# A change to a kernel

A Trainium2 kernel in raw Bass. Each change is traced through the code before it is run; then its result is given, and at the end why.

## The inputs

From the reference program:

~~~python
D_MODEL = 1024
BATCH = 1
SEQ = 512
DEPTH = 1
GLA_HEADS = 4
GLA_DK = D_MODEL // 8
GLA_DV = D_MODEL // 4
GLA_GATE_RANK = 16
GLA_TAU = 16.0
GLA_CHUNK = 64
GLA_K_WIDTH = GLA_HEADS * GLA_DK
GLA_V_WIDTH = GLA_HEADS * GLA_DV
ATT_GROUPS = ((128, 1), (512, 4), (2048, 16))
ATT_HEADS_PER_GROUP = 8
ATT_HEAD_DIM = 64
ATT_BLOCK = 128
ROT_DIM = ATT_HEAD_DIM // 4
ROPE_THETA = 500000.0
ATT_QKV_WIDTH = len(ATT_GROUPS) * ATT_HEADS_PER_GROUP * ATT_HEAD_DIM
ATT_OUT_WIDTH = ATT_HEADS_PER_GROUP * ATT_HEAD_DIM
IN_SPLIT_SIZES = (GLA_K_WIDTH, GLA_K_WIDTH, GLA_V_WIDTH, GLA_V_WIDTH, GLA_GATE_RANK,
                  ATT_QKV_WIDTH, ATT_QKV_WIDTH, ATT_QKV_WIDTH, D_MODEL, D_MODEL)
IN_WIDTH = sum(IN_SPLIT_SIZES)
N_EXPERTS = 32
TOP_K = 4
EXPERT_FF = D_MODEL
SWIGLU_LIMIT = 7.0
SWIGLU_ALPHA = 1.702
MOE_BLOCK = 128
EPS = 1e-5
kernel_name = 'hybrid_gla_dilated_attn_moe'
_drawn_inputs = setup_inputs
def setup_inputs(seed: int = 0) -> dict:
    key = jax.random.key(seed)
    ks = jax.random.split(key, 17)
    def nrm(k, shape, scale):
        return jax.random.normal(k, shape, jnp.float32) * scale
    return {
        'x': nrm(ks[0], (BATCH, SEQ, D_MODEL), 1.0),
        'norm_mix_g': 1.0 + nrm(ks[1], (DEPTH, D_MODEL), 0.02),
        'w_in': nrm(ks[2], (DEPTH, D_MODEL, IN_WIDTH), D_MODEL ** -0.5),
        'gla_gate_up': nrm(ks[3], (DEPTH, GLA_GATE_RANK, GLA_K_WIDTH), GLA_GATE_RANK ** -0.5),
        'gla_gate_bias': nrm(ks[4], (DEPTH, GLA_K_WIDTH), 0.1),
        'gla_norm_g': 1.0 + nrm(ks[5], (DEPTH, GLA_DV), 0.02),
        'w_branch_gla': nrm(ks[6], (DEPTH, GLA_V_WIDTH, D_MODEL), GLA_V_WIDTH ** -0.5),
        'w_branch_att': nrm(ks[7], (DEPTH, ATT_OUT_WIDTH, D_MODEL), ATT_OUT_WIDTH ** -0.5),
        'w_mix_out': nrm(ks[8], (DEPTH, D_MODEL, D_MODEL), D_MODEL ** -0.5),
        'norm_ffn_g': 1.0 + nrm(ks[9], (DEPTH, D_MODEL), 0.02),
        'router_w': nrm(ks[10], (DEPTH, D_MODEL, N_EXPERTS), D_MODEL ** -0.5),
        'router_b': nrm(ks[11], (DEPTH, N_EXPERTS), 0.01),
        'expert_w_gate_up': nrm(ks[12], (DEPTH, N_EXPERTS, D_MODEL, 2 * EXPERT_FF), D_MODEL ** -0.5),
        'expert_b_gate_up': nrm(ks[13], (DEPTH, N_EXPERTS, 2 * EXPERT_FF), 0.01),
        'expert_w_down': nrm(ks[14], (DEPTH, N_EXPERTS, EXPERT_FF, D_MODEL), EXPERT_FF ** -0.5),
        'expert_b_down': nrm(ks[15], (DEPTH, N_EXPERTS, D_MODEL), 0.01),
        'norm_final_g': 1.0 + nrm(ks[16], (D_MODEL,), 0.02),
    }
def setup_inputs(seed=0):
    import zlib
    import numpy as np
    out = dict(_drawn_inputs(seed))
    spreads = {}
    factors = {'expert_b_gate_up': 8.0, 'expert_b_down': 8.0, 'norm_final_g': 2.859}
    for name, (base, spread) in spreads.items():
        noise = np.random.default_rng([zlib.crc32(name.encode()), seed]).standard_normal(out[name].shape)
        drawn = base * np.exp(spread * noise) if base else spread * noise
        out[name] = jnp.asarray(drawn.astype(out[name].dtype))
    for name, factor in factors.items():
        out[name] = (out[name] * factor).astype(out[name].dtype)
    return out
~~~

## The kernel

This version passes the check below. Parts that the changes do not touch are left out, as marked.

~~~python
import math
from contextlib import ExitStack, contextmanager
import numpy as np
import concourse.bass as bass
from concourse import mybir
F32 = mybir.dt.float32
F32R = mybir.dt.float32r
I32 = mybir.dt.int32
U32 = mybir.dt.uint32
ALU = mybir.AluOpType
ACT = mybir.ActivationFunctionType
AX = mybir.AxisListType
P = 128
SEQ, D_MODEL = 512, 1024
NB = SEQ // P
KT = D_MODEL // P
HALF_KT = KT // 2
COLS = 512
GLA_HEADS, GLA_DK, GLA_DV, GLA_CHUNK, GLA_RANK = 4, 128, 256, 64, 16
# ... lines 20 to 22 left out
ATT_GROUPS = ((128, 1), (512, 4), (2048, 16))
ATT_HEADS, HEAD_DIM, ROT_DIM, ROPE_THETA = 8, 64, 16, 500000.0
RES = 4
# ... lines 26 to 28 left out
QUARTER = P // RES
# ... lines 30 to 34 left out
COL_GLR = COL_GR + GLA_V_WIDTH
COL_AQ = COL_GLR + GLA_RANK
COL_AV = COL_AQ + 2 * ATT_QKV
COL_GATE = COL_AV + ATT_QKV
N_EXPERTS, TOP_K, FF = 32, 4, D_MODEL
FIRST_SLOTS = 96
MOST_FURTHER = SEQ * TOP_K // (FIRST_SLOTS + 1)
SWIGLU_LIMIT, SWIGLU_ALPHA = 7.0, 1.702
EPS = 1e-5
def shape_constants():
    c = {}
    c["identity"] = np.eye(P, dtype=np.float32)
    half = ROT_DIM // 2
# ... lines 48 to 54 stand in the diff
    even, odd = own - own % 2, np.where(own % 2 == 1, own, np.maximum(own - 1, 1))
    k0 = (P * np.stack([even, odd], axis=1)[:, :, None] + t[None, None, :]).reshape(P, 2 * P)[None]
    window = ATT_GROUPS[0][0]
    ok0 = (q - k0 >= 0) & (q - k0 <= window)
    lag = np.broadcast_to(t[:, None] - t[None, :], (RES, P, P))
    ok1 = lag >= 0
    ok2 = (lag >= 0) & (lag % (ATT_GROUPS[2][1] // RES) == 0)
    ok = np.concatenate([ok0, ok1, ok2], axis=2)
    c["att_mask"] = np.where(ok, 0.0, MASKED).astype(np.float32)
    i = np.arange(P)
    same = (i[:, None] // GLA_CHUNK) == (i[None, :] // GLA_CHUNK)
    c["gla_mask"] = np.where((i[:, None] <= i[None, :]) & same, np.finfo(np.float32).max, 0).astype(np.float32)
# ... lines 67 to 83 left out
        self.engine, self.semaphore, self.at, self.n = engine, semaphore, 0, 0
# ... lines 85 to 89 left out
        self.before = self.at + self.n
        self.at, self.n = self.before + i * per_iteration, 0
    def leave(self, iterations, per_iteration):
        assert self.n == per_iteration, (self.n, per_iteration)
        self.at, self.n = self.before + iterations * per_iteration, 0
class Kernel:
    def __init__(self, nc, t):
        self.nc, self.t, self.groups = nc, t, 0
    def sem(self, name):
        handle = self.nc.alloc_semaphore(name=name)
        if self.stage_sems is not None:
            self.stage_sems.append(handle)
        return handle
# ... lines 103 to 110 left out
    def sb(self, stack, name, shape, dt=F32):
        return stack.enter_context(self.nc.sbuf_tensor(name, shape, dt))
    def build(self):
        nc = self.nc
        with ExitStack() as top:
# ... lines 116 to 118 left out
            self.chain_sem = {e: self.sem(f"chain_{e}") for e in ("pe", "act", "dve", "pool", "sp")}
            self.chain = {}
            self.loaded = [self.sem(f"chunk_loaded{c}") for c in range(2)]
            self.hi_done = [self.sem(f"chunk_hi_done{c}") for c in range(2)]
            self.lo_done = [self.sem(f"chunk_lo_done{c}") for c in range(2)]
            self.chunk_used = self.sem("chunk0_used")
            self.bank_full = [self.sem(f"bank_full{b}") for b in range(NB)]
            self.bank_free = [self.sem(f"bank_free{b}") for b in range(NB)]
# ... lines 127 to 133 left out
            self.table = nc.dram_tensor("slots_of_experts", [(P + 1) * N_EXPERTS, 2], F32).ap()
            self.bias_table = nc.dram_tensor("biases_hi_lo", [N_EXPERTS, 4, 2, COLS], F32).ap()
            self.yg_away = nc.dram_tensor("y_glaT_away", [P, KT * SEQ], F32).ap()
            self.yg_stored, self.yg_back = self.sem("y_gla_stored"), self.sem("y_gla_back")
# ... lines 138 to 141 left out
            with ExitStack() as late:
# ... lines 143 to 147 left out
                with ExitStack() as moe:
                    self.bias_split = self.sb(moe, "bias_hi_lo", [P, 2, COLS], F32R)
                    self.bias_rows = [self.sb(moe, f"bias_rows{u}", [P, COLS]) for u in range(2)]
                    self.bias_in = [self.sem(f"bias_rows_in{u}") for u in range(2)]
# ... lines 152 to 155 left out
                    self.chunk_loaded = [self.sem(f"expert_chunk_loaded{j}") for j in range(self.RING)]
# ... lines 157 to 187 left out
        self.low = self.sb(stack, "att_window0_low_then_y_att_split", [P, KT, SEQ], F32R)
# ... lines 189 to 203 left out
        self.raw = [self.sb(stack, f"chunk{c}", [P, HALF_KT, COLS]) for c in range(2)]
        self.whi = [self.sb(stack, f"chunk_hi{c}", [P, HALF_KT, COLS], F32R) for c in range(2)]
        self.wlo = [self.sb(stack, f"chunk_lo{c}", [P, HALF_KT, COLS], F32R) for c in range(2)]
    def load_group(self, sp, g, source):
        for c in range(2):
            sp.wait_ge(self.lo_done[c], g)
            sp.dma_start(self.raw[c][:], source(c)).then_inc(self.loaded[c], 16)
    def split_hi(self, act, g, c):
        act.wait_ge(self.loaded[c], g * 16 + 16)
        act.wait_ge(self.bank_full[NB - 1] if c else self.chunk_used, g)
        act.copy(self.whi[c][:], self.raw[c][:]).then_inc(self.hi_done[c], 1)
    def split_lo(self, dve, g, c):
        dve.wait_ge(self.hi_done[c], g + 1)
        dve.tensor_tensor(self.wlo[c][:], self.raw[c][:], self.whi[c][:].bitcast(F32),
                          ALU.subtract).then_inc(self.lo_done[c], 1)
    def multiply_group(self, pe, g, tokens, weights_stay=False, lhs=None, between=None, ready=None):
        for c in range(2):
            pe.wait_ge(self.lo_done[c], g + 1)
            if ready:
                ready(c)
            for b in range(NB):
                if c == 0:
                    pe.wait_ge(self.bank_free[b], g)
                last = self.multiply_block(pe, c, b, self.bank[b], tokens, weights_stay, lhs)
                if c == 1:
                    last.then_inc(self.bank_full[b], 1)
            if c == 0:
                last.then_inc(self.chunk_used, 1)
                if between:
                    between()
    def multiply_block(self, pe, c, b, bank, tokens, weights_stay=False, lhs=None):
        x_hi, x_lo = lhs or (self.x_hi, self.x_lo)
        for kk in range(HALF_KT):
            k = HALF_KT * c + kk
            hi, lo = self.whi[c], self.wlo[c]
# ... lines 239 to 247 left out
    def w_in_chunk(self, col):
        def source(c):
            return self.t["w_in"][0, c * HALF_KT * P:(c + 1) * HALF_KT * P, bass.ds(col, COLS)].rearrange(
                "(k p) n -> p k n", p=P)
        return source
    @staticmethod
    def block_of(b):
# ... lines 255 to 258 left out
    def run_groups(self, kind, engine, base, n, source=None, tokens=None, weights_stay=False, lhs=None,
                   evacuate=None, next_split=False):
        def step(i, last):
            g = base + i
            if kind == "load":
                self.load_group(engine, g, lambda c: source(i)(c))
            elif kind == "multiply":
                self.multiply_group(engine, g, tokens, weights_stay, lhs)
            else:
                split = self.split_hi if kind == "hi" else self.split_lo
                more = next_split or not last
                if more:
                    split(engine, g + 1, 0)
                if evacuate:
                    for b in range(NB):
                        engine.wait_ge(self.bank_full[b], g + 1)
                        evacuate(i, b).then_inc(self.bank_free[b], 1)
                if more:
                    split(engine, g + 1, 1)
        start, n = n if isinstance(n, tuple) else (0, n)
        if kind in ("load", "multiply"):
            with engine.Fori(start, n) as i:
                step(i, False)
        else:
            if n - start > 1:
                with engine.Fori(start, n - 1) as i:
                    step(i, False)
            step(n - 1, True)
    def gla(self, stack):
        nc, t = self.nc, self.t
        H, L = GLA_HEADS, SEQ
        qk = self.sb(stack, "gla_qkT", [P, 2, H, L])
# ... lines 291 to 299 left out
    def gla_stage(self, stack, qk, v, sg, b_sum, mask, kdT, decay):
        nc, t = self.nc, self.t
        H, L = GLA_HEADS, SEQ
        GROUPS_QK, GROUPS_V, GROUPS_R = 2 * GLA_K_WIDTH // COLS, GLA_V_WIDTH // COLS, GLA_V_WIDTH // COLS
        base = self.groups
        base_r, base_v = base + GROUPS_QK, base + GROUPS_QK + GROUPS_R
        self.groups = base_att = base_v + GROUPS_V
        C, STEPS, LAST_UPDATE = GLA_CHUNK, 2 * NB, N_CHUNKS - 1
# ... lines 308 to 330 left out
        scaled, turned, xh_done, xl_done = (self.sem(n) for n in ("x_scaled", "x_turned", "xh_done", "xl_done"))
# ... lines 332 to 337 left out
        at = self.sb(stack, "products_masked", [P, 3, 2, P])
# ... lines 339 to 355 left out
        place = lambda d: divmod(d, 2)
# ... lines 357 to 364 left out
        with nc.Block() as block:
            @block.sync
            def _(sp):
                for b in range(NB):
                    sp.dma_start(x[:, b, :], t["x"][0, b * P:(b + 1) * P, :]).then_inc(x_in[b], 16)
                self.load_group(sp, base, self.w_in_chunk(COL_GQ))
                sp.dma_start(w_lr[:], t["w_in"][0, :, COL_GLR:COL_GLR + P].rearrange("(k p) n -> p k n", p=P)
                             ).then_inc(lr_in, 16)
                self.load_group(sp, base + 1, self.w_in_chunk(COL_GK))
                sp.wait_ge(lr_cleared, 2)
                for n in range(4):
                    sp.dma_start(up[n * QUARTER:n * QUARTER + GLA_RANK, :], t["gla_gate_up"][0]).then_inc(up_in, 16)
                sp.dma_start(bias[:], t["gla_gate_bias"][0].rearrange("(h p) -> p h", p=P),
                             allow_slow_non_contiguous=True).then_inc(small_in, 16)
                sp.dma_start(keep[:], t["scan_keep"]).then_inc(small_in, 16)
                sp.dma_start(g_row[:], t["gla_norm_g"][0:1, :].partition_broadcast(P).rearrange("p a n -> p (a n)")).then_inc(small_in, 16)
                for j in range(2):
                    sp.dma_start(mask[:, j, :], t["gla_mask"]).then_inc(mask_in, 16)
                for first, col, n in ((base_r, COL_GR, GROUPS_R), (base_v, COL_GV, GROUPS_V)):
                    with sp.Fori(0, n) as i:
                        self.load_group(sp, first + i, lambda c: self.w_in_chunk(col + COLS * i)(c))
                self.load_group(sp, base_att, self.w_in_chunk(COL_AQ))
                self.load_group(sp, base_att + 1, self.w_in_chunk(COL_AQ + COLS))
            @block.gpsimd
            def _(pool):
                link = self.link("pool", pool)
                link(pool.memset(minus_half[:], -0.5))
                pool.memset(up[:], 0.0).then_inc(lr_cleared, 1)
                pool.memset(w_lr_split[:].bitcast(F32), 0.0).then_inc(lr_cleared, 1)
                for b in range(NB):
                    pool.wait_ge(mean_done, b + 1)
                    pool.tensor_tensor(rs[:, b:b + 1], ss[:, b:b + 1], minus_half[:], ALU.pow).then_inc(powed, 1)
                pool.memset(at[:], 0.0).then_inc(S["cleared"], 1)
                for d in range(STEPS):
                    pool.wait_ge(S["y_means"], d + 1)
                    pool.tensor_tensor(y_rs[:, d, :], y_ss[:, d, :], minus_half[:, 0:1].to_broadcast([P, 2]),
                                       ALU.pow).then_inc(S["y_powed"], 1)
            @block.tensor
            def _(pe):
                def front(d):
# ... lines 405 to 408 left out
                    else:
                        pe.wait_ge(self.bank_free[0], base_att)
# ... lines 411 to 416 left out
                    else:
                        pe.wait_ge(self.bank_free[1], base_att)
# ... lines 419 to 422 left out
                    last.then_inc(S["products"], 1)
                def updates(d):
# ... lines 425 to 428 left out
                    else:
                        pe.wait_ge(self.bank_free[2], base_att)
                        pe.wait_ge(self.bank_free[3], base_att)
# ... lines 432 to 437 left out
                def inside_chunks(d):
# ... lines 439 to 442 left out
                    for j in range(2):
                        if n:
                            pe.matmul(o_of(d, j), at[:, d % 3, j, :], v[:, n, values(2 * pair + j)], start=(j == 0), stop=False)
                        else:
                            for c in range(2):
                                rows = slice(c * C, (c + 1) * C)
# ... lines 449 to 468 left out
                def last_turns():
# ... lines 470 to 472 left out
                for i in range(2 * NB):
# ... lines 474 to 480 left out
                    last.then_inc(turned, 1)
                pe.wait_ge(xl_done, 2 * NB)
                self.run_groups("multiply", pe, base, GROUPS_QK, weights_stay=True)
# ... lines 484 to 489 left out
                self.run_groups("multiply", pe, base_r, 1, tokens=self.block_of)
# ... lines 491 to 495 left out
                self.run_groups("multiply", pe, base_r + 1, GROUPS_R + GROUPS_V - 1, tokens=self.block_of)
# ... lines 497 to 507 left out
                    if d >= 2:
                        turn_y(d - 2)
                    from_states(d)
# ... lines 511 to 517 stand in the diff
                act.dma_start(g, t["norm_mix_g"][0:1, :].partition_broadcast(P).rearrange("p a n -> p (a n)")).then_inc(g_in, 16)
                act.dma_start(self.ident[:], t["identity"]).then_inc(ident_in, 16)
                def square(b):
                    act.wait_ge(x_in[b], 16)
# ... lines 522 to 526 left out
                for b in range(NB):
                    if b + 2 < NB:
                        square(b + 2)
                    for i in (2 * b, 2 * b + 1):
                        act.wait_ge(turned, i + 1)
                        act.copy(part_of(self.x_hi, i), bank_of(i)).then_inc(xh_done, 1)
# ... lines 533 to 536 left out
                act.copy(w_lr_split[:, :, 0:3, 0:GLA_RANK], w_rank.unsqueeze(2).to_broadcast([P, KT, 3, GLA_RANK])).then_inc(lr_hi, 1)
                self.run_groups("hi", act, base, GROUPS_QK, next_split=True,
                                evacuate=lambda i, b: act.copy(qk[:, i, b, :] if isinstance(i, int) else
# ... lines 540 to 542 left out
                act.copy(lrT[:], self.bank[4]).then_inc(lr_out, 1)
                act.wait_ge(up_in, 64)
                act.copy(up_split[:], up[:]).then_inc(up_hi, 1)
                self.run_groups("hi", act, base_r, GROUPS_R, next_split=True,
                                evacuate=lambda i, b: act.activation(sg[:, b, bass.ds(i * COLS, COLS)],
# ... lines 548 to 559 left out
                for i in range(GROUPS_V):
# ... lines 561 to 563 left out
                    for b in range(NB):
                        act.wait_ge(self.bank_full[b], base_v + i + 1)
                        act.copy(v[:, b, i * COLS:(i + 1) * COLS], self.bank[b]).then_inc(self.bank_free[b], 1)
                    if i + 1 < GROUPS_V:
                        self.split_hi(act, base_v + i + 1, 1)
                def kd_out(d):
# ... lines 570 to 572 left out
                    act.copy(kd[:, d % 2, :, :].rearrange("p j n -> p (j n)"), kd_bank[:, 0:2 * P]).then_inc(S["kd_out"], 1)
# ... lines 574 to 599 left out
            def _(dve):
                link = self.link("dve", dve)
                def mean(b):
                    dve.wait_ge(squared, b + 1)
                    dve.tensor_scalar(ss[:, b:b + 1], ss[:, b:b + 1], 1.0 / D_MODEL, EPS, ALU.mult,
                                      ALU.add).then_inc(mean_done, 1)
# ... lines 606 to 638 left out
                for h in range(H):
                    dve.wait_ge(z_full, h + 1)
                    dve.tensor_scalar(z[:, h, :], self.bank[4 + h], bias[:, h:h + 1], None,
                                      ALU.add).then_inc(z_out, 1)
                def decays(h):
                    dve.wait_ge(grown, h + 1)
                    dve.wait_ge(self.bank_free[h], base + 1)
# ... lines 646 to 649 left out
                    dve.wait_ge(self.bank_free[h], base + 2)
                    dve.tensor_tensor(kdT[:, h, :], qk[:, 1, h, :], kdT[:, h, :], ALU.mult).then_inc(kd_done, 1)
                    dve.wait_ge(shrunk, h + 1)
                    dve.wait_ge(kd_done, h + 1)
                    dve.tensor_tensor(qk[:, 1, h, :], qk[:, 1, h, :], shrink[:, h, :], ALU.mult).then_inc(decays_done, 1)
                def gate_rows(i):
                    for b in range(NB):
                        dve.wait_ge(self.bank_free[b], base_r + i + 1)
# ... lines 658 to 679 left out
                def mask_products(d):
                    dve.wait_ge(S["products"], d + 1)
# ... lines 682 to 685 left out
                def states(d, i):
# ... lines 687 to 691 left out
                    for j in range(2):
# ... lines 693 to 696 left out
                        else:
                            dve.wait_ge(S["state_done"], states_until(d) + 1 + j if i else states_until(d - 1))
                            dve.scalar_tensor_tensor(out=new, in0=state[c % 3][:, h, :], scalar=decay[:, h, c:c + 1],
                                                     in1=u_of(c, j), op0=ALU.mult, op1=ALU.add).then_inc(S["state_done"], 1)
                def mean_squares(d):
                    dve.wait_ge(S["y_squared"], 2 * d + 2)
                    dve.tensor_scalar(y_ss[:, d, :], y_ss[:, d, :], 1.0 / GLA_DV, EPS, ALU.mult,
                                      ALU.add).then_inc(S["y_means"], 1)
# ... lines 705 to 734 left out
                self.split_lo(dve, base_att + 1, 0)
    def attention(self, stack):
        G = len(ATT_GROUPS)
        q = self.back
        k = self.sb(stack, "att_kT", [P, (G - 1) * HALF_KT, SEQ])
        near = [self.sb(stack, f"att_{x}T_window0", [P, HALF_KT, SEQ]) for x in ("q", "k")]
        v = self.sb(stack, "att_v", [P, G, NB, ATT_OUT])
        mask = self.sb(stack, "att_mask_sb", [P, 2, ATT_KEYS])
        with self.stage() as s:
            self.attention_stage(s, q, k, near, v, mask)
    def attention_stage(self, stack, q, k, near, v, mask):
        nc, t = self.nc, self.t
# ... lines 747 to 756 stand in the diff
        BUFS, T_BUFS = 4, 4
# ... lines 758 to 767 stand in the diff
        S = {n: self.sem("att_" + n) for n in ("scores", "max_done", "exp_done", "inverted", "probs_done", "probs_turned",
                                               "probsT", "pv_done", "pair_out")}
        mask_in = [self.sem(f"att_mask_in{i}") for i in range(2)]
        SCALE = HEAD_DIM ** -0.5
        scores = lambda m: self.bank[4 + m % BUFS]
        flat = lambda ap: ap.rearrange("p a n -> p (a n)")
        half = lambda h: slice(h * HEAD_DIM, (h + 1) * HEAD_DIM)
# ... lines 775 to 781 stand in the diff
                with sp.Fori(2, 3 * G + 1) as i:
                    self.load_group(sp, base + i, lambda c: self.w_in_chunk(COL_AQ + COLS * i)(c))
                for r in range(2, RES):
                    sp.wait_ge(S["max_done"], HEADS * (r - 1))
                    sp.dma_start(mask[:, r % 2, :], t["att_mask"][r]).then_inc(mask_in[r % 2], 16)
                for c in range(2):
                    sp.wait_ge(self.lo_done[c], base_gate + 1)
                    sp.dma_start(self.raw[c][:], self.w_in_chunk(COL_GATE + COLS)(c)).then_inc(self.loaded[c], 16)
# ... lines 790 to 812 stand in the diff
                        for at, keys in (((0, 2 * P), (tiles[0] * P, (tiles[1] + 1) * P)),) if whole else (
                                ((0, P), (tiles[0] * P, (tiles[0] + 1) * P)), ((P, 2 * P), (tiles[1] * P, (tiles[1] + 1) * P))):
                            for h in range(2):
                                pe.matmul(scores(2 * j + h)[i * QUARTER:(i + 1) * QUARTER, slice(*at)], q_near[half(h), p, asked],
                                          k_near[half(h), p, slice(*keys)], start=True, stop=True)
                    for g in (1, 2):
                        at = 2 * P + (g - 1) * P
                        for h in range(2):
                            last = pe.matmul(scores(2 * j + h)[:, at:at + P], q[half(h), (g - 1) * HALF_KT + p, in_residue],
                                             k[half(h), (g - 1) * HALF_KT + p, in_residue], start=True, stop=True)
                            if g == 2:
                                last.then_inc(S["scores"], 1)
                def turn_probs(m):
# ... lines 826 to 828 left out
                    else:
                        pe.wait_ge(self.bank_free[m], base_gate)
# ... lines 831 to 834 left out
                def values(j):
# ... lines 836 to 839 left out
                    else:
                        pe.wait_ge(self.bank_free[2 + j], base_gate)
                    Q = QUARTER
                    parts = ((1, r, 2, 0, P), (2, r, 3, 0, P), (0, 0, 0, 0, 2 * Q), (0, 2, 0, 2 * Q, P), (0, 1, 1, Q, 3 * Q),
                             (0, 3, 1, 3 * Q, P))
                    for n, (g, block, tile, first, end) in enumerate(parts):
                        for h in range(2):
                            last = pe.matmul(self.bank[2 + j % 2][half(h), first:end], v[:, g, block, half(2 * p + h)],
# ... lines 848 to 855 stand in the diff
                        last = self.multiply_block(pe, c, b, self.bank[4 + b], None, weights_stay=True)
# ... lines 857 to 865 stand in the diff
                for j in range(PAIRS):
                    turn_probs(2 * j)
                    turn_probs(2 * j + 1)
                    if j:
# ... lines 870 to 873 left out
                        pe.wait_ge(S["max_done"], 2 * PAIRS)
                        gate_blocks(0, range(NB)).then_inc(self.chunk_used, 1)
                gate_blocks(1, (0, 1))
                values(PAIRS - 1)
# ... lines 878 to 901 stand in the diff
                    if m >= BUFS:
                        act.wait_ge(S["inverted"], m - BUFS + 1)
                    act.activation(neg[u], neg[u], ACT.Exp, bias=low[:, u:u + 1], scale=-1.0,
                                   accum_out=den[:, u:u + 1]).then_inc(S["exp_done"], 1)
                def probsT(m):
                    act.wait_ge(S["probs_turned"], m + 1)
                    if m >= T_BUFS:
                        act.wait_ge(S["pv_done"], (m - T_BUFS) // 2 + 1)
                    act.copy(flat(pT[:, m % T_BUFS, :, :]), self.bank[m % 2]).then_inc(S["probsT"], 1)
                def pair_out(j):
                    r, p = divmod(j, HEADS // 2)
                    act.wait_ge(S["pv_done"], j + 1)
                    act.copy(self.ya[:, p, r:SEQ:RES], self.bank[2 + j % 2][:, 0:P]).then_inc(S["pair_out"], 1)
                act.wait_ge(self.yg_stored, 16)
                for i in range(G):
                    self.split_hi(act, base_v + i + 1, 0)
                    if i + 1 == G:
                        exps(0)
                        exps(1)
                    for b in range(NB):
                        act.wait_ge(self.bank_full[b], base_v + i + 1)
                        act.copy(v[:, i, b, :], self.bank[b]).then_inc(self.bank_free[b], 1)
                    if i + 1 < G:
                        self.split_hi(act, base_v + i + 1, 1)
                for j in range(PAIRS):
                    if j + 1 < PAIRS:
# ... lines 928 to 933 left out
                    if j + 2 == PAIRS:
                        self.split_hi(act, base_gate, 1)
                self.split_hi(act, base_gate + 1, 0)
                pair_out(PAIRS - 1)
# ... lines 938 to 977 stand in the diff
                        dve.wait_ge(mask_in[r % 2], 16)
                    dve.wait_ge(S["scores"], m + 1)
                    if m >= BUFS:
                        dve.wait_ge(S["probs_turned"], m - BUFS + 1)
                        dve.wait_ge(S["exp_done"], m - BUFS + 1)
                    dve.tensor_tensor_reduce(out=neg[u], in0=scores(m)[:, 0:ATT_KEYS], in1=mask[:, r % 2, :],
                                             scale=-SCALE, scalar=3.0e38, op0=ALU.add, op1=ALU.min,
                                             accum_out=low[:, u:u + 1]).then_inc(S["max_done"], 1)
# ... lines 986 to 997 left out
                dve.wait_ge(masks_in, 32)
# ... lines 999 to 1018 left out
    def mix_and_route(self, stack):
        nc, t = self.nc, self.t
        GATES, GLA, MIX = 2 * D_MODEL // COLS, D_MODEL // COLS, D_MODEL // COLS
        base = self.groups
        base_att = base + GATES
# ... lines 1024 to 1028 left out
        S = {n: self.sem("mix_" + n) for n in ("y_hi", "y_lo", "x_in", "att_gated", "added", "merged_hi", "merged_lo",
                                               "gates_ready")}
        att_full = [self.sem(f"att_branch_full{b}") for b in range(NB)]
# ... lines 1032 to 1049 left out
        low = self.sb(stack, "minus_top", [P, NB])
# ... lines 1051 to 1056 left out
        before = self.sb(stack, "before_r", [P, P], F32R)
# ... lines 1058 to 1062 left out
        R = {n: self.sem("route_" + n) for n in ("in", "bias_in", "bias_hi", "bias_lo", "half_set", "squared", "early", "means",
# ... lines 1064 to 1070 left out
        with nc.Block() as block:
            @block.sync
            def _(sp):
# ... lines 1074 to 1116 left out
            def _(pool):
                pool.wait_ge(S["merged_lo"], KT)
                pool.memset(half[:], -0.5).then_inc(R["half_set"], 1)
                pool.memset(raw_ones[:], 1.0).then_inc(R["half_set"], 1)
                for rows in self.bias_rows:
                    pool.memset(rows[:], 0.0).then_inc(R["rows_cleared"], 1)
                pool.memset(self.lists[:, :, 0], 8.0 * SEQ).then_inc(R["empty"], 1)
                pool.memset(self.lists[:, :, 1], 0.0).then_inc(R["empty"], 1)
                pool.wait_ge(R["half_set"], 2)
                for b in range(NB):
                    pool.wait_ge(R["means"], b + 1)
                    pool.tensor_tensor(rs[:, b:b + 1], ms[:, b:b + 1], half[:], ALU.pow).then_inc(R["powed"], 1)
                self.last_row = pool.to_reg(SEQ - 1)
                pool.wait_ge(self.residual_stored, 16 * NB)
                pool.memset(self.h[:, 0, :], 0.0).then_inc(E_S["cleared"], 1)
                pool.wait_ge(E_S["cleared"], 1)
                pool.wait_ge(self.normed_stored, 16 * NB)
                self.gather(pool, 0, 0, first=True)
            @block.tensor
            def _(pe):
# ... lines 1137 to 1144 left out
                self.run_groups("multiply", pe, base, (2, GATES), weights_stay=True)
# ... lines 1146 to 1172 left out
                def turn(n):
# ... lines 1174 to 1231 left out
            def _(act):
# ... lines 1233 to 1241 left out
                self.run_groups("hi", act, base, (1, GATES), next_split=True, evacuate=gate_out)
# ... lines 1243 to 1299 left out
            def _(dve):
# ... lines 1301 to 1335 left out
                def add(b, i):
# ... lines 1337 to 1355 left out
                    dve.tensor_scalar(low[:, b:b + 1], top[:, b, 0:1], -1.0, None, ALU.mult).then_inc(R["low"], 1)
# ... lines 1357 to 1439 left out
    RING, SLOTS = 8, 4
# ... lines 1441 to 1451 left out
    def load_bias_rows(self, sp, e, u):
        rows = self.bias_rows[u % 2]
# ... lines 1454 to 1459 left out
    def hi(self, act, c, i=0):
# ... lines 1461 to 1488 left out
        pool.indirect_dma_start(self.table, bass.IndirectOffsetOnAxis(ap=self.address[:, b, j:j + 1], axis=0),
                                self.record[:, b, j, :], None, bounds_check=last, oob_is_err=False).then_inc(self.moe["placed"], 16)
# ... lines 1491 to 1494 left out
        at = bass.ds(e, 1)
        dve.tensor_copy(self.index[u][:], self.lists[:, at, 0]).then_inc(self.moe["index"], 1)
        dve.tensor_copy(self.weight[u][:], self.lists[:, at, 1]).then_inc(self.moe["index"], 1)
    def gather(self, pool, e, u, first=False):
# ... lines 1499 to 1522 left out
    def experts(self, stack):
        nc, t = self.nc, self.t
        E, W, GU, BODY, TURN, SLOTS, RING = N_EXPERTS, self.WIDE, self.GU, self.PER_BODY, self.PER_TURN, self.SLOTS, self.RING
        whi, wlo = self.expert_hi, self.expert_lo
        rows, y, a = (self.h[:, b, :] for b in range(3))
# ... lines 1528 to 1530 left out
        hi, lo, list_hot, list_rows, list_index, list_take, gather = (
# ... lines 1532 to 1547 left out
        taken = slice(0, FIRST_SLOTS)
        turned = lambda f: self.bank[6 + f].rearrange("p (k n) -> p k n", n=P)[:, :, taken]
        def scatter(pool, e, u, first=False):
# ... lines 1551 to 1556 left out
        def turn_rows(pe, e):
            pe.wait_ge(S["gathered"], 16 * e + 16)
            for f in range(2):
                for k in range(HALF_KT):
                    last = pe.transpose(turned(f)[:, k, :], rows[taken, (HALF_KT * f + k) * P:(HALF_KT * f + k + 1) * P],
                                        self.ident[taken, taken])
                last.then_inc(S["x_turned"], 1)
# ... lines 1564 to 1631 left out
        def gate_sigmoid(act, e, first=False):
# ... lines 1633 to 1636 left out
        def rows_out(act, e0, i, u):
            e = i * self.UNROLL + e0
            for m in range(2):
                act.wait_ge(S["slots_free"], TURN * i + self.body_chunk(e0, BODY - 1) + 1 + SLOTS)
                if e0:
                    act.wait_ge(S["scattered"], 16 * e)
                act.activation(y[:, m * COLS:(m + 1) * COLS], y_banks[m], ACT.Copy,
                               scale=weight[u][:, 0:1]).then_inc(S["y_out"], 1)
# ... lines 1645 to 1656 left out
        def swiglu_in(dve, e, c, i, first=False):
# ... lines 1658 to 1668 left out
        def swiglu_out(dve, e, first=False):
# ... lines 1670 to 1729 left out
        with nc.Block() as block:
            @block.sync
            def _(sp):
# ... lines 1733 to 1767 left out
            def _(pool):
# ... lines 1769 to 1800 left out
            def _(act):
                turned_hi(act, 0, S["x_turned"], S["x_hi"], a_hi)
                for c in range(SLOTS, GU):
                    hi(act, c)
                    if c == GU - 2:
                        turned_hi(act, 1, S["x_turned"], S["x_hi"], x_hi)
                    if c == SLOTS:
                        act.wait_ge(S["weights_turned"], 1)
                        act.copy(self.weightsT[:], self.bank[5][0:3 * E, :]).then_inc(S["weights_out"], 1)
                over_bodies(act, body_act)
                first = self.body_chunk(LAST, 0)
                gate_sigmoid(act, LAST)
                hi(act, first)
                hi(act, first + 1)
                turned_hi(act, LAST, S["act_turned"], S["aT_hi"], x_hi)
                hi(act, first + 2)
                rows_out(act, LAST - 1, 0, (LAST - 1) % self.UNROLL)
                hi(act, first + 3)
                act.wait_ge(S["slots_free"], first + 4 + SLOTS)
                for m, bank in enumerate(last_banks):
                    act.activation(y_hi[:, m * COLS:(m + 1) * COLS], bank, ACT.Copy,
                                   scale=weight[LAST % self.UNROLL][:, 0:1]).then_inc(S["y_hi"], 1)
                for b in range(NB):
                    act.wait_ge(S["summed"], b + 1)
                    if b >= 2:
                        act.wait_ge(S["squared"], b - 1)
                    act.activation(squares[b % 2][:], self.total_sb[b], ACT.Square,
                                   accum_out=ss[:, b:b + 1]).then_inc(S["squared"], 1)
                further_act(act)
            @block.vector
            def _(dve):
# ... lines 1832 to 1877 left out
            def _(pe):
# ... lines 1879 to 1921 left out
    def further_memory(self, stack):
        E, W, RING = N_EXPERTS, self.WIDE, 4
        F = self.further = {}
        F["ring"] = [self.sb(stack, f"further_chunk{j}", [P, 2, W]) for j in range(RING)]
        F["bias"] = self.sb(stack, "further_biases", [E, 2 * W])
        F["rows"] = self.sb(stack, "further_rows", [P, W])
# ... lines 1928 to 1936 left out
        F["place"] = self.sb(stack, "further_place", [P, NB])
# ... lines 1938 to 1944 left out
    def further_blocks(self):
        nc, t = self.nc, self.t
        E, N, W, RING = N_EXPERTS, self.CHUNKS, self.WIDE, 4
        wgu, wd = t["expert_w_gate_up"][0], t["expert_w_down"][0]
        F = self.further
        ring, bias, rows, xT, gv, uv, sg, a, aT, y, hot = (F[n] for n in (
            "ring", "bias", "rows", "xT", "gv", "uv", "sg", "a", "aT", "y", "hot"))
        slot_no, starts, one, pick, place, none, index, weight, squares, ss, rs, half = (F[n] for n in (
# ... lines 1953 to 1958 left out
        loaded = [self.sem(f"further_loaded{j}") for j in range(RING)]
        flat = lambda ap: ap.rearrange("p k n -> p (k n)")
        def when_any(engine, body, first=None, then=None):
# ... lines 1962 to 2082 left out
        def further_pe(pe):
            pe.sem_inc(S["used"], RING)
            def turn(src, f_done):
# ... lines 2086 to 2144 left out
~~~

## The check

Each version is built for the chip and then run in the instruction-level simulator with its race detector on. The run must end, and the outputs must be finite and agree with the reference within bounds. A version can fail by a data race, a semaphore race, a deadlock, NaN or inf, wrong values, a read of memory that it has not written, or a refusal by the build. The simulator fills memory that was never written with NaN and refuses most reads of bytes that still belong to an earlier tile.

## Change 1, to the kernel above

~~~diff
--- before.py
+++ after.py
@@ -48,7 +48,9 @@
     inv = (np.float32(ROPE_THETA) ** (-np.arange(half, dtype=np.float32) * np.float32(2.0 / ROT_DIM))).astype(np.float32)
     ang = (np.arange(SEQ, dtype=np.float32)[:, None] * inv[None, :]).astype(np.float32)
     cos, sin = np.cos(ang).astype(np.float32), np.sin(ang).astype(np.float32)
-    c["rope"] = np.concatenate([cos, cos, -sin, sin], axis=1).astype(np.float32)
+    by_residue = np.arange(SEQ).reshape(SEQ // RES, RES).T.reshape(-1)
+    c["rope_T"] = np.stack([np.tile(a[order].T, (ATT_HEADS, 1)) for order in (np.arange(SEQ), by_residue) for a in (cos, sin)],
+                           axis=1).astype(np.float32)
     t, r = np.arange(P), np.arange(RES)
     q = (RES * t[None, :] + r[:, None])[:, :, None]
     own = t // QUARTER
@@ -511,7 +513,7 @@
                 pe.wait_ge(S["kd_out"], STEPS)
                 pe.wait_ge(S["masked"], STEPS)
                 pe.wait_ge(S["state_done"], states_until(STEPS))
-                self.multiply_group(pe, base_att, self.block_of, between=last_turns)
+                self.multiply_group(pe, base_att, None, weights_stay=True, between=last_turns)
             @block.scalar
             def _(act):
                 link = self.link("act", act)
@@ -747,10 +749,8 @@
         G, HALF = len(ATT_GROUPS), ROT_DIM // 2
         base, base_v = self.groups, self.groups + 2 * G
         self.groups = base_gate = base_v + G
-        rope = self.sb(stack, "rope_sb", [P, NB, 2 * ROT_DIM])
-        rope_in, rotated, turned, stored, masks_in = (self.sem("att_" + n) for n in (
-            "rope_in", "rotated", "turned", "stored", "masks_in"))
-        prod = self.sem("att_rope_products")
+        rope_in, taken, products, rotated, put_back, masks_in = (self.sem("att_" + n) for n in (
+            "rope_in", "halves_taken", "rope_products", "rotated", "halves_put_back", "masks_in"))
         q_near, k_near = near
         HEADS, TILES = ATT_HEADS, ATT_KEYS // P
         PAIRS = RES * HEADS // 2
@@ -758,10 +758,19 @@
         neg_a = self.sb(stack, "att_negated", [P, 2, ATT_KEYS])
         neg_b = self.h[:, NB // 2:, :].rearrange("p b n -> p (b n)")
         neg = [neg_a[:, 0, :], neg_a[:, 1, :], neg_b[:, 0:ATT_KEYS], neg_b[:, ATT_KEYS:2 * ATT_KEYS]]
-        rows_and_turn = self.sb(stack, "qk_rows_then_probsT", [P, NB * COLS + 2 * HEADS * ROT_DIM])
-        pT = rows_and_turn[:, 0:T_BUFS * TILES * P].rearrange("p (u i n) -> p u i n", u=T_BUFS, i=TILES)
-        row = rows_and_turn[:, 0:NB * COLS].rearrange("p (b n) -> p b n", n=COLS)
-        turn = rows_and_turn[:, NB * COLS:].rearrange("p (a h n) -> p a h n", a=2, h=HEADS)
+        halves_and_pT = self.sb(stack, "qk_halves_then_probsT", [P, T_BUFS * TILES * P])
+        pT = halves_and_pT[:].rearrange("p (u i n) -> p u i n", u=T_BUFS, i=TILES)
+        turning = HEADS * HALF
+        halves = halves_and_pT[0:turning, 0:2 * SEQ].rearrange("p (s n) -> p s n", n=SEQ)
+        rope = self.low[0:turning, 0:4, :].bitcast(F32)
+        by_cos, by_sin = self.low[0:turning, 4:6, :].bitcast(F32), self.low[0:turning, 6:8, :].bitcast(F32)
+        places = ((q_near, 0), (q, 0), (q, HALF_KT), (k_near, 0), (k, 0), (k, HALF_KT))
+        def halves_of(i):
+            qk, at = places[i]
+            for h in range(2):
+                for s in range(2):
+                    yield (qk[h * HEAD_DIM + s * HALF:h * HEAD_DIM + (s + 1) * HALF, at:at + HALF_KT, :],
+                           halves[h * turning // 2:(h + 1) * turning // 2, s, :].rearrange("(k d) n -> d k n", d=HALF))
         low = self.sb(stack, "att_minus_max", [P, BUFS])
         den = self.sb(stack, "att_sum", [P, BUFS])
         inv = self.sb(stack, "att_inverse_sum", [P, BUFS])
@@ -775,7 +784,7 @@
         with nc.Block() as block:
             @block.sync
             def _(sp):
-                sp.dma_start(rope[:], t["rope"].rearrange("(b p) n -> p b n", p=P)).then_inc(rope_in, 16)
+                sp.dma_start(rope, t["rope_T"]).then_inc(rope_in, 16)
                 sp.dma_start(self.yg_away, self.yg[:].rearrange("p k n -> p (k n)")).then_inc(self.yg_stored, 16)
                 for r in range(2):
                     sp.dma_start(mask[:, r, :], t["att_mask"][r]).then_inc(masks_in, 16)
@@ -790,23 +799,26 @@
                     if c == 0:
                         sp.wait_ge(S["max_done"], 2 * PAIRS)
                         sp.dma_start(q[:].rearrange("p k n -> p (k n)"), self.yg_away).then_inc(self.yg_back, 16)
+            @block.gpsimd
+            def _(pool):
+                for i in range(2 * G):
+                    for b in range(NB):
+                        pool.wait_ge(self.bank_free[b], base + i + 1)
+                    pool.wait_ge(put_back, 64 * i)
+                    for rows, half_rows in halves_of(i):
+                        pool.dma_start(half_rows, rows).then_inc(taken, 16)
+                    pool.wait_ge(rotated, i + 1)
+                    for rows, half_rows in halves_of(i):
+                        pool.dma_start(rows, half_rows).then_inc(put_back, 16)
             @block.tensor
             def _(pe):
-                def turn_rows(i):
-                    for b in range(NB):
-                        pe.wait_ge(rotated, NB * i + b + 1)
-                        pe.wait_ge(stored, NB * i)
-                        for d in range(HALF_KT):
-                            last = pe.transpose(self.bank[4 + b][:, d * P:(d + 1) * P],
-                                                row[:, b, d * P:(d + 1) * P], self.ident[:])
-                        last.then_inc(turned, 1)
                 def score(j):
                     r, p = divmod(j, HEADS // 2)
                     in_residue = slice(r * P, (r + 1) * P)
                     if j >= 2:
                         pe.wait_ge(S["max_done"], 2 * j - 2)
                     elif j == 0:
-                        pe.wait_ge(stored, NB * 2 * G)
+                        pe.wait_ge(put_back, 64 * 2 * G)
                     for i, tiles in enumerate(((0, 1), (0, 1), (2, 1), (2, 3))):
                         asked = slice(i * P + r, (i + 1) * P, RES)
                         whole = tiles[1] == tiles[0] + 1
@@ -848,8 +860,6 @@
                                              pT[:, (2 * j + h) % T_BUFS, tile, first:end],
                                              start=(n == 0), stop=(n == len(parts) - 1))
                     last.then_inc(S["pv_done"], 1)
-                def qk_group(i, before=None):
-                    self.multiply_group(pe, base + i, self.block_of, between=before)
                 def gate_blocks(c, blocks):
                     pe.wait_ge(self.lo_done[c], base_gate + 1)
                     for b in blocks:
@@ -857,9 +867,8 @@
                         if c:
                             last.then_inc(self.bank_full[b], 1)
                     return last
-                with pe.Fori(1, 2 * G) as i:
-                    qk_group(i, lambda: turn_rows(i - 1))
-                self.multiply_group(pe, base_v, self.block_of, between=lambda: turn_rows(2 * G - 1))
+                self.run_groups("multiply", pe, base, (1, 2 * G), weights_stay=True)
+                self.multiply_group(pe, base_v, self.block_of)
                 self.multiply_group(pe, base_v + 1, self.residue)
                 self.multiply_group(pe, base_v + 2, self.residue, between=lambda: score(0))
                 score(1)
@@ -878,24 +887,20 @@
                 gate_blocks(1, (2, 3))
             @block.scalar
             def _(act):
-                def rows_out(i, b):
-                    act.wait_ge(turned, NB * i)
-                    return act.copy(row[:, b, :], self.bank[b])
-                for b in range(NB):
-                    act.copy(row[:, b, :], self.bank[b]).then_inc(self.bank_free[b], 1)
+                def out(i):
+                    qk, at = places[i]
+                    for b in range(NB):
+                        act.wait_ge(self.bank_full[b], base + i + 1)
+                        place, tile = qk[:, at + b, :], self.bank[b]
+                        if i % G:
+                            place, tile = place.rearrange("p (r n) -> p r n", r=RES), tile.rearrange("p (n r) -> p r n", r=RES)
+                        act.copy(place, tile).then_inc(self.bank_free[b], 1)
+                out(0)
                 self.split_hi(act, base + 1, 1)
-                self.split_hi(act, base + 2, 0)
-                for b in range(NB):
-                    act.wait_ge(self.bank_full[b], base + 2)
-                    rows_out(1, b).then_inc(self.bank_free[b], 1)
-                self.split_hi(act, base + 2, 1)
-                self.run_groups("hi", act, base, (2, G + 1), next_split=True, evacuate=rows_out)
-                self.split_hi(act, base + G + 2, 0)
-                for b in range(NB):
-                    act.wait_ge(self.bank_full[b], base + G + 2)
-                    rows_out(G + 1, b).then_inc(self.bank_free[b], 1)
-                self.split_hi(act, base + G + 2, 1)
-                self.run_groups("hi", act, base, (G + 2, 2 * G), next_split=True, evacuate=rows_out)
+                for i in range(1, 2 * G):
+                    self.split_hi(act, base + i + 1, 0)
+                    out(i)
+                    self.split_hi(act, base + i + 1, 1)
                 def exps(m):
                     u = m % BUFS
                     act.wait_ge(S["max_done"], m + 1)
@@ -938,40 +943,23 @@
             @block.vector
             def _(dve):
                 dve.wait_ge(rope_in, 16)
-                def near_block(qk, b):
-                    return qk[:, :, b * P:(b + 1) * P], self.bank[4 + b].rearrange("p (d n) -> p d n", n=P)
-                def residues_of_block(qk, at, b):
-                    place = qk[:, bass.ds(at * HALF_KT, HALF_KT), :].rearrange("p d (r n) -> p d r n", r=RES)
-                    return (place[:, :, :, b * QUARTER:(b + 1) * QUARTER],
-                            self.bank[4 + b].rearrange("p (d n r) -> p d r n", r=RES, n=QUARTER))
-                def rotate(i, qk, at=None):
-                    for b in range(NB):
-                        heads = row[:, b, :].rearrange("p (h n) -> p h n", n=HEAD_DIM)
-                        table = lambda a, n: rope[:, b, a:a + n].unsqueeze(1).to_broadcast([P, ATT_HEADS, n])
-                        dve.wait_ge(self.bank_free[b], base + i + 1)
-                        dve.wait_ge(rotated, NB * i + b)
-                        dve.tensor_tensor(turn[:, 0], heads[:, :, 0:ROT_DIM], table(0, ROT_DIM), ALU.mult).then_inc(prod, 1)
-                        dve.tensor_tensor(turn[:, 1, :, 0:HALF], heads[:, :, HALF:ROT_DIM], table(ROT_DIM, HALF),
-                                          ALU.mult).then_inc(prod, 1)
-                        dve.tensor_tensor(turn[:, 1, :, HALF:], heads[:, :, 0:HALF], table(ROT_DIM + HALF, HALF),
-                                          ALU.mult).then_inc(prod, 1)
-                        dve.wait_ge(prod, 3 * (NB * i + b + 1))
-                        dve.tensor_tensor(heads[:, :, 0:ROT_DIM], turn[:, 0], turn[:, 1], ALU.add).then_inc(rotated, 1)
-                    for b in range(NB):
-                        dve.wait_ge(turned, NB * i + b + 1)
-                        out, turned_rows = near_block(qk, b) if at is None else residues_of_block(qk, at, b)
-                        dve.tensor_copy(out, turned_rows).then_inc(stored, 1)
+                def rotate(i):
+                    order = 2 if i % G else 0
+                    cos, sin = rope[:, order, :], rope[:, order + 1, :]
+                    dve.wait_ge(taken, 64 * (i + 1))
+                    dve.wait_ge(rotated, i)
+                    dve.tensor_tensor(by_cos, halves, cos.unsqueeze(1).to_broadcast([turning, 2, SEQ]), ALU.mult).then_inc(products, 1)
+                    dve.scalar_tensor_tensor(out=by_sin[:, 0, :], in0=halves[:, 1, :], scalar=-1.0, in1=sin,
+                                             op0=ALU.mult, op1=ALU.mult).then_inc(products, 1)
+                    dve.tensor_tensor(by_sin[:, 1, :], halves[:, 0, :], sin, ALU.mult).then_inc(products, 1)
+                    dve.wait_ge(products, 3 * (i + 1))
+                    dve.tensor_tensor(halves, by_cos, by_sin, ALU.add).then_inc(rotated, 1)
                 self.split_lo(dve, base + 1, 1)
-                rotate(0, q_near)
-                for first, qk in ((0, q), (G, k)):
-                    if first:
-                        for c in range(2):
-                            self.split_lo(dve, base + first + 1, c)
-                        rotate(first, k_near)
-                    with dve.Fori(1, G) as i:
-                        for c in range(2):
-                            self.split_lo(dve, base + first + i + 1, c)
-                        rotate(first + i, qk, i - 1)
+                rotate(0)
+                for i in range(1, 2 * G):
+                    for c in range(2):
+                        self.split_lo(dve, base + i + 1, c)
+                    rotate(i)
                 def mask_and_max(m):
                     r, u = m // HEADS, m % BUFS
                     if m % HEADS == 0 and r >= 2:
~~~

### Trace

1. The diff, in order.
 - Constants: `c["rope"]` becomes `c["rope_T"]`, shape [64, 4, 512].
 - GLA's last multiply, group `base_att`, becomes `weights_stay=True`.
 - Attention semaphores become `taken`, `products`, `rotated`, `put_back`.
 - `halves_and_pT` is [P, 2048]. `rope`, `by_cos` and `by_sin` are views of `self.low`.
 - `halves_of` gives four pairs of SBUF patterns per group.
 - SP loads `rope_T`. A new gpsimd body moves rows out and back.
 - PE loses `turn_rows`; `score(0)` waits `put_back` 384.
 - ACT's `out(i)` writes q and k from banks 0 to 3.
 - DVE's `rotate(i)` works on 64 partitions.

2. Layout of the products. With `weights_stay`, bank b should hold 128 output columns by 512 tokens, as the GLA q/k groups use it. `out(i)` puts bank b in `qk[:, at + b, :]`. For i=0 that is `q_near[:, 0..3, :]`; for i=5 it is `k[:, 4..7, :]`. Six groups land in six places, in the order of the weight columns (q 0..2, k 0..2). `score` reads window g at `(g - 1) * HALF_KT + p`, which agrees.

3. Residue order. For i%3 != 0 the source is `"p (n r) -> p r n"` and the destination `"p (r n) -> p r n"`, so token 4n+r goes to 128r+n. `by_residue` is `reshape(128, 4).T`, the same order. Table slots are 0,1 natural and 2,3 by residue; `order = 2 if i % G else 0` picks them. This agrees.

4. Arithmetic. The first half gets x1·cos + (−x2·sin), the second x2·cos + x1·sin. The old table's -sin, sin gave the same. Each `tile(..., (8, 1))` gives row 8m+d the frequency d, for `turning` = 8·8 = 64 rows.

5. Do the chunk pipelines still meet?
 - `out(0)` waits `bank_full` base+1, which the GLA stage's PE raises.
 - DVE does `split_lo(base + 1, 1)`, then `rotate(0)`. That waits `taken` 64, hence pool's `bank_free` at base+1, hence `out(0)`. Nothing there waits on DVE's next split.
 - Middle trip i=3: ACT splits base+4 chunk 0 after `chunk_used` base+4, evacuates group base+3, then splits chunk 1. DVE follows with both lows and `rotate(3)`.
 - Last trip i=5: ACT and DVE split base+6 = base_v, which PE multiplies after `(1, 2 * G)`. ACT next splits base_v+1. No cycle appears.

6. Could `taken` be met by the wrong DMAs? Four DMAs of 16 make 64 per group. The next four are issued only after `wait_ge(put_back, 64 * i)`, and those put-backs follow `rotated` = i, which follows DVE's wait on `taken`. At i=0 the values are 64 and 64, at i=3 256 and 256, at i=5 384 and 384. Each wait needs every increment issued so far, so the Trainium skill's warning in "DMA: Bandwidth & Descriptors" about two DMAs sharing a semaphore does not bite.

7. Is a half overwritten while being stored back? Group i+1 is loaded into `halves` only after all four put-backs of i. DVE writes `halves` only after that load. `by_cos` of i+1 follows `wait_ge(rotated, i)` with the shifted index, so the previous addition has read both products. The three products are counted by `products` 3, 12, 18 at trips 0, 3, 5. Ordered.

8. Could `pT` meet `halves`? `probsT` follows `probs_turned`, behind the score chain, whose first PE wait is `put_back` 384. `q` is reloaded from `yg_away` only after `max_done` 64. The removed `turn_rows` also freed banks 4 to 7 of readers before `score`; no remaining printed q/k rotation uses those banks. Closed.

9. Operands of the vector work. `halves`, `by_cos` and `by_sin` start at partition 0 and are FP32 in SBUF. Columns 0:1024 of `halves_and_pT` fit in 2048. Slots 0..3, 4..5 and 6..7 of `self.low` are disjoint. Other users of `self.low` in the left-out lines cannot be checked. The tensor shrinks from 2304 to 2048 floats and `rope_sb` disappears, so space does not grow.

10. The DMA patterns. The q/k side is `qk[h*64+s*8 : +8, at:at+4, :]`: 8 partitions by 4 by 512, with partitions in dim 0 only. The other side is `halves[h*32:(h+1)*32, s, :].rearrange("(k d) n -> d k n", d=HALF)`. Dim 0 is d, one partition per step, count 8; dim 1 is k, a step of 8 whole partitions, count 4. Does k reach partitions 8, 16 and 24? The Trainium skill's "DMA: Bandwidth & Descriptors" says an SBUF-side pattern whose non-leading dimension steps whole partitions builds and runs but mis-addresses. The partition comes from dim 0 alone, and later steps run inside that partition's row.

11. Following that for i=0, h=0, s=0. The tensor's row is 2048 floats, 8192 bytes. The k step is 8·2048 = 16384 floats, 65536 bytes along the same partition. k=0 lands on partitions 0..7 properly. k=1, 2, 3 go 64, 128 and 192 KiB further along those partitions, in other tensors or past the end of usable memory. With h=1 only partitions 32..39 are filled. Partitions 8..31 and 40..63 of `halves` are then unwritten when `tensor_tensor(by_cos, halves, ...)` reads all 64 rows. Nothing else printed writes them first.

12. Under flat partition-by-row indexing the same pattern would be exactly right: `"(k d)"` matches the tiled rope rows, and put-back inverts it. So the result turns on whether the run applies the chip's addressing; no printed line settles that.

13. Weighing. Semaphores, order and arithmetic close, and no possible race outranks the addressing. The one serious place is the k dimension of `halves_of`, used on every one of the 48 DMAs. If it is addressed as the chip does, the first failure is certain on every schedule: a read of unwritten rows of `halves` or an access outside the tensor. The forecast is that failure, with substantial doubt because flat addressing would make the change pass.

Verdict before the run: it reads memory that it has not written, or goes out of bounds (chance of passing: 48 in 100).

### Result

The version was refused by the build.

~~~text
AssertionError: Cannot rearrange SBTensorHandle or PSumTensorHandle across different partitions
  line 746, in attention: self.attention_stage(s, q, k, near, v, mask)
  line 802, in attention_stage: @block.gpsimd
  line 808, in _: for rows, half_rows in halves_of(i):
  line 773, in halves_of: halves[h * turning // 2:(h + 1) * turning // 2, s, :].rearrange("(k d) n -> d k n", d=HALF))
~~~

## Trying a fix

Step 10 names the faulty dimension: `halves_of` splits 32 partitions with `"(k d) n -> d k n"`, and the build refuses that at line 773. A repair has to give each of the four k tiles its own eight-partition pair, raising 64 to 256 per group in the waits on `taken` and `put_back`.

~~~diff
--- before.py
+++ after.py
@@ -770,6 +770,8 @@
             for h in range(2):
                 for s in range(2):
-                    yield (qk[h * HEAD_DIM + s * HALF:h * HEAD_DIM + (s + 1) * HALF, at:at + HALF_KT, :],
-                           halves[h * turning // 2:(h + 1) * turning // 2, s, :].rearrange("(k d) n -> d k n", d=HALF))
+                    for n in range(HALF_KT):
+                        first = h * turning // 2 + n * HALF
+                        yield (qk[h * HEAD_DIM + s * HALF:h * HEAD_DIM + (s + 1) * HALF, at + n, :],
+                               halves[first:first + HALF, s, :])
         low = self.sb(stack, "att_minus_max", [P, BUFS])
         den = self.sb(stack, "att_sum", [P, BUFS])
@@ -805,5 +807,5 @@
                     for b in range(NB):
                         pool.wait_ge(self.bank_free[b], base + i + 1)
-                    pool.wait_ge(put_back, 64 * i)
+                    pool.wait_ge(put_back, 256 * i)
                     for rows, half_rows in halves_of(i):
                         pool.dma_start(half_rows, rows).then_inc(taken, 16)
@@ -819,5 +821,5 @@
                         pe.wait_ge(S["max_done"], 2 * j - 2)
                     elif j == 0:
-                        pe.wait_ge(put_back, 64 * 2 * G)
+                        pe.wait_ge(put_back, 256 * 2 * G)
                     for i, tiles in enumerate(((0, 1), (0, 1), (2, 1), (2, 3))):
                         asked = slice(i * P + r, (i + 1) * P, RES)
@@ -947,5 +949,5 @@
                     order = 2 if i % G else 0
                     cos, sin = rope[:, order, :], rope[:, order + 1, :]
-                    dve.wait_ge(taken, 64 * (i + 1))
+                    dve.wait_ge(taken, 256 * (i + 1))
                     dve.wait_ge(rotated, i)
                     dve.tensor_tensor(by_cos, halves, cos.unsqueeze(1).to_broadcast([turning, 2, SEQ]), ALU.mult).then_inc(products, 1)
~~~

Each DMA now pairs eight consecutive partitions with eight others and 512 contiguous columns, so nothing is rearranged across partitions. The starts 0, 8, 16, 24 and 32 to 56 fill all 64 rows in the table's order. Sixteen DMAs give 256 per group and 1536 in all, matching the three waits. Space is unchanged. The remaining risk is a hidden second fault, chiefly left-out users of `self.low` or the changed q/k layout; a pass is more likely. Chance of passing: 77 in 100.

The patched version was refused by the build.

~~~text
DOES NOT COMPILE: [INTERNAL_ERROR] [NCC_INLA001] Unhandled exception with message: === BIR verification failed ===
Reason: Instruction output is consumed by FP32r matmult I-3991 but is not rounded to FP32r
Instruction: I-1472
Opcode: DMACopy
Instruction Source: (DMACopy: I-1472)Source Kernel "kernel:"File "kernel.py",line 789
Output index: 0
Argument AP:
Access Pattern: [[4096,64],[1,2048]]
Offset: 0
Memory Location: {att_window0_low_then_y_att_split}@SB<0,34688>(128x16384)#Internal DebugInfo: <att_window0_low_then_y_att_split||[128, 8, 512]>
[cut]
~~~

### A second try, on top of the first

The first fault is gone; a second one that it hid now shows. The message names `att_window0_low_then_y_att_split`, which is `self.low`, declared F32R. Its pattern, 64 partitions by 2048 elements at offset 0, is `rope`, filled by the DMA of `rope_T` through `.bitcast(F32)`. A matmul, I-3991, consumes that memory as FP32r, so an unrounded writer is refused. `by_cos` and `by_sin` make the same slip with F32 vector outputs in slots 4 to 7. A repair needs 4096 F32 columns elsewhere. `v` is F32, holds 3·4·512 = 6144 if `ATT_OUT` is 512, and is idle until the value groups. ACT waits `yg_stored` before writing it; the rope load gets that wait too. ACT must also wait for `rotated` 6, since value group `base_v` can fill its banks while `rotate(5)` still reads.

~~~diff
--- before.py
+++ after.py
@@ -763,6 +763,6 @@
         turning = HEADS * HALF
         halves = halves_and_pT[0:turning, 0:2 * SEQ].rearrange("p (s n) -> p s n", n=SEQ)
-        rope = self.low[0:turning, 0:4, :].bitcast(F32)
-        by_cos, by_sin = self.low[0:turning, 4:6, :].bitcast(F32), self.low[0:turning, 6:8, :].bitcast(F32)
+        rope = v[0:turning, 0, :, :]
+        by_cos, by_sin = v[0:turning, 1, 0:2, :], v[0:turning, 1, 2:4, :]
         places = ((q_near, 0), (q, 0), (q, HALF_KT), (k_near, 0), (k, 0), (k, HALF_KT))
         def halves_of(i):
@@ -787,6 +787,7 @@
             @block.sync
             def _(sp):
+                sp.dma_start(self.yg_away, self.yg[:].rearrange("p k n -> p (k n)")).then_inc(self.yg_stored, 16)
+                sp.wait_ge(self.yg_stored, 16)
                 sp.dma_start(rope, t["rope_T"]).then_inc(rope_in, 16)
-                sp.dma_start(self.yg_away, self.yg[:].rearrange("p k n -> p (k n)")).then_inc(self.yg_stored, 16)
                 for r in range(2):
                     sp.dma_start(mask[:, r, :], t["att_mask"][r]).then_inc(masks_in, 16)
@@ -921,4 +922,5 @@
                     act.copy(self.ya[:, p, r:SEQ:RES], self.bank[2 + j % 2][:, 0:P]).then_inc(S["pair_out"], 1)
                 act.wait_ge(self.yg_stored, 16)
+                act.wait_ge(rotated, 2 * G)
                 for i in range(G):
                     self.split_hi(act, base_v + i + 1, 0)
~~~

All three scratch views become F32 memory that already takes F32 writes, so no unrounded value reaches `self.low`. The new waits close no cycle: the store needs nothing from the block, and `rotate(5)` needs nothing that ACT issues after its new wait. ACT rewrites `v` whole before `values` reads it, and no space is added. What remains is a left-out use of the bytes of `v`, or a fault first visible in simulation; a pass is more likely. Chance of passing: 76 in 100.

The patched version passed the check.

The run confirms the eight-partition DMAs, the counts of 256 and the move out of `self.low`; nothing was run on a chip. The patch cures both faults. It gives up overlaps: on SP the rope load and everything behind it now wait for the store of `self.yg`, and ACT's `split_hi` of group `base_v + 1` and its first `v` copies wait for `rotate(5)`. The message as printed names only the DMA of the table; that `by_cos` and `by_sin` in `self.low` would be refused too was not shown by a build.

## Why change 1 failed

The rule for the first fault comes from the assertion: in raw Bass an SBUF slice may not be rearranged across partitions. It fits the Trainium skill's page "DMA: Bandwidth & Descriptors", by which an SBUF-side DMA pattern takes its partitions from dim 0 alone. Before the change no DMA moved q and k rows between partitions; `pe.transpose` and DVE copies did that work, with `p` kept whole in front.

The second refusal has its own rule, stated by the verifier: the output of an instruction that it finds consumed by an FP32r matmul has to be rounded to FP32r. The DMA of F32 data does not round, and `.bitcast(F32)` on the view does not exempt it. The matmul I-3991 is not among the printed lines that can be identified, so whether it would read the table's own bytes, or bytes written over them later, is not shown. Before the change the table had a tensor of its own, `rope_sb`, and the products lay in `rows_and_turn`, both F32, so these lines never wrote `self.low`.

On a chip. The build refuses this version, so no program exists and nothing reaches a chip.

The trace in hindsight. Step 10 found the deciding pattern, but it took over "builds and runs but mis-addresses" as the outcome. Step 12 then said "no printed line settles that" and kept both flat and per-partition addressing open. Neither asked whether `.rearrange` itself accepts a split partition axis on an SBUF slice. The question was visible: `"(k d) n -> d k n"` splits dim 0, whereas printed SBUF rearranges such as `"p k n -> p (k n)"` and `"p (u i n) -> p u i n"` keep `p` whole in front, and patterns such as `"(k p) n -> p k n"` are on DRAM tensors. The assertion text is not printed before the run. A read of unwritten or outside memory was therefore forecast where a refusal by the build was due, and step 11's addresses describe a program that was never built.

Step 9 missed the second fault. It called `by_cos` and `by_sin` FP32 and checked that the slots of `self.low` are disjoint, but did not ask what an F32 write means for a tensor declared F32R. Its name, which ends in `y_att_split`, hinted at later use as a split matmul operand. The printed `pool.memset(w_lr_split[:].bitcast(F32), 0.0)` passes, so a bitcast write alone did not show that the build would refuse. Step 13 is false where it calls the k dimension "the one serious place" and the failure in a run certain under the chip's addressing: the declared type of `self.low` was a second place, and no run was reached.

Step 8 also misstates a count: `PAIRS = RES * HEADS // 2` is 16, so `sp.wait_ge(S["max_done"], 2 * PAIRS)` waits for 32, not 64. This has no part in either failure.

To carry over. When a change to a raw Bass kernel adds a rearrange to an SBUF slice, check whether its pattern splits or moves the partition axis; this builder refuses that there with an assertion. Separate slices with separate DMAs, one for each block of partitions, avoid such a rearrange. When a change borrows a tensor as scratch, check its declared type too: the build can refuse a DMA that writes plain F32 data through a bitcast into memory that an FP32r matmul consumes.
